# A change to a kernel

A Trainium2 kernel in Tile for eight cores. Each change is traced through the code before it is run; then its result is given, and at the end why.

## The inputs

From the reference program:

~~~python
D_MODEL = 2048
BATCH = 1
SEQ = 512
DEPTH = 1
GRID_W = 64
ROPE_THETA = 10000.0
RMS_EPS = 1e-6
Q_BLOCK = 128
N_HEADS_A = 8
N_KV_A = 2
HEAD_DIM_A = 128
GROUPS_A = N_HEADS_A // N_KV_A
N_HEADS_B = 8
Q_LORA = 512
KV_LORA = 512
NOPE_DIM_B = 128
ROPE_DIM_B = 64
V_DIM_B = 128
QK_DIM_B = NOPE_DIM_B + ROPE_DIM_B
D_FF = ((8 * D_MODEL // 3 + 255) // 256) * 256
PLE_DIM = 256
COL_SIZES = (
    N_HEADS_A * HEAD_DIM_A,
    N_KV_A * HEAD_DIM_A,
    N_KV_A * HEAD_DIM_A,
    Q_LORA,
    KV_LORA,
    ROPE_DIM_B,
    D_MODEL,
    D_MODEL,
)
IN_COLS = sum(COL_SIZES)
SPLITS = tuple(int(s) for s in np.cumsum(COL_SIZES)[:-1])
kernel_name = "hybrid_gqa_mla_gated_encoder_block"
_drawn_inputs = setup_float32
def setup_float32(seed: int = 0) -> dict:
    key = jax.random.key(0)
    ks = jax.random.split(key, 32)
    f32 = jnp.float32
    def w(k, shape, fan_in):
        return jax.random.normal(k, shape, f32) * (fan_in ** -0.5)
    def gain(k, n):
        return 1.0 + 0.02 * jax.random.normal(k, (DEPTH, n), f32)
    return {
        "x": jax.random.normal(ks[0], (BATCH, SEQ, D_MODEL), f32),
        "p": jax.random.normal(ks[1], (DEPTH, BATCH, SEQ, PLE_DIM), f32),
        "g_mix": gain(ks[2], D_MODEL),
        "w_in": w(ks[3], (DEPTH, D_MODEL, IN_COLS), D_MODEL),
        "q_norm_a": gain(ks[4], HEAD_DIM_A),
        "k_norm_a": gain(ks[5], HEAD_DIM_A),
        "q_a_norm": gain(ks[6], Q_LORA),
        "w_q_b": w(ks[7], (DEPTH, Q_LORA, N_HEADS_B * QK_DIM_B), Q_LORA),
        "kv_a_norm": gain(ks[8], KV_LORA),
        "w_kv_b": w(ks[9], (DEPTH, KV_LORA, N_HEADS_B * (NOPE_DIM_B + V_DIM_B)), KV_LORA),
        "w_a_out": w(ks[10], (DEPTH, N_HEADS_A * HEAD_DIM_A, D_MODEL), N_HEADS_A * HEAD_DIM_A),
        "w_b_out": w(ks[11], (DEPTH, N_HEADS_B * V_DIM_B, D_MODEL), N_HEADS_B * V_DIM_B),
        "w_o": w(ks[12], (DEPTH, D_MODEL, D_MODEL), D_MODEL),
        "g_ffn": gain(ks[13], D_MODEL),
        "w_gate_up": w(ks[14], (DEPTH, D_MODEL, 2 * D_FF), D_MODEL),
        "w_down": w(ks[15], (DEPTH, D_FF, D_MODEL), D_FF),
        "g_ple": gain(ks[16], D_MODEL),
        "w_ple_gate": w(ks[17], (DEPTH, D_MODEL, D_MODEL), D_MODEL),
        "w_ple_proj": w(ks[18], (DEPTH, PLE_DIM, D_MODEL), PLE_DIM),
        "g_ple_post": gain(ks[19], D_MODEL),
        "g_final": 1.0 + 0.02 * jax.random.normal(ks[20], (D_MODEL,), f32),
    }
def setup_float32(seed=0):
    import zlib
    import numpy as np
    out = dict(_drawn_inputs(seed))
    spreads = {}
    factors = {'g_mix': 8.0,
     'q_norm_a': 8.0,
     'k_norm_a': 8.0,
     'q_a_norm': 8.0,
     'kv_a_norm': 8.0,
     'g_ffn': 4.1,
     'g_ple': 64.0,
     'g_ple_post': 55.248,
     'g_final': 8.263}
    for name, (base, spread) in spreads.items():
        noise = np.random.default_rng([zlib.crc32(name.encode()), seed]).standard_normal(out[name].shape)
        drawn = base * np.exp(spread * noise) if base else spread * noise
        out[name] = __import__('jax').numpy.asarray(drawn.astype(out[name].dtype))
    for name, factor in factors.items():
        out[name] = (out[name] * factor).astype(out[name].dtype)
    return out
def setup_inputs():
    return {k: jnp.asarray(v).astype(jnp.bfloat16) for k, v in setup_float32(0).items()}
~~~

## The kernel

This version passes the check below.

~~~python
import numpy as np
import concourse.bass as bass
from concourse import mybir
from concourse.libnrt import PhysicalAddress, get_dma_mask_from_physical, logical_to_physical_core_id
F32 = mybir.dt.float32
BF = mybir.dt.bfloat16
F16 = mybir.dt.float16
FR = mybir.dt.float32r
ALU = mybir.AluOpType
ACT = mybir.ActivationFunctionType
AX = mybir.AxisListType
EPS = 1e-6
ALL = ("core_a", "core_b", "hbm")
def input_shard_spec():
    return {
        "w_q_b": (None, None, ALL),
        "w_kv_b": (None, None, ALL),
        "w_a_out": (None, None, ALL),
        "w_b_out": (None, None, ALL),
        "w_o": (None, None, ALL),
        "w_down": (None, None, ALL),
        "w_ple_gate": (None, None, ALL),
        "w_ple_proj": (None, None, ALL),
        "g_ffn": (None, ALL),
        "g_ple": (None, ALL),
        "g_ple_post": (None, ALL),
        "g_final": (ALL,),
    }
def rope_tables():
    row = np.repeat(np.arange(8, dtype=np.float32), 64)
    col = np.tile(np.arange(64, dtype=np.float32), 8)
    def cs(d):
        half = d // 2
        inv = (1.0 / (np.float32(10000.0) ** (np.arange(0, half, 2, dtype=np.float32) / half))).astype(np.float32)
        a = np.stack([row[:, None] * inv[None], col[:, None] * inv[None]], 1).astype(np.float32)
        return np.cos(a), np.sin(a)
    ca, sa = cs(128)
    cb, sn = cs(64)
    cbf = np.stack([cb, cb], 2).reshape(512, 64)
    sbf = np.stack([-sn, sn], 2).reshape(512, 64)
    t = np.concatenate([ca.reshape(512, 64), sa.reshape(512, 64), cbf, sbf], 1).astype(np.float32)
    return t.reshape(4, 128, 256).transpose(1, 0, 2).reshape(128, 1024).copy()
def kernel(tc, ins, outs):
    nc = tc.nc
    out = outs[0]
    G8 = [list(range(8))]
    V, A, T, P, SY = nc.vector, nc.scalar, nc.tensor, nc.gpsimd, nc.sync
    pid = nc.partition_id()
    rope_d = nc.inline_tensor(rope_tables(), name="rope_c")
    ET = mybir.EngineType
    sync_dep = lambda a, b, why: tc.add_manual_dep(
        a.ins, b.ins.name, mybir.DependencyInfo(mybir.DependencyClass.Sync, mybir.DependencyReason.DATA), reason=why
    )
    with (
        tc.sbuf_pool(name="main", bufs=1) as mp,
        tc.psum_pool(name="ps", bufs=8) as pp,
        tc.manual_schedule(engines={ET.PE, ET.Activation, ET.DVE, ET.Pool, ET.SP}),
    ):
        cnt = [0]
        wpool = [None]
        def sb(shape, dt, name, pool=None):
            return (pool or mp).tile(shape, dt, name=name)
        def wk(shape, dt, tag):
            cnt[0] += 1
            return wpool[0].tile(shape, dt, name=f"{tag}{cnt[0]}", tag=tag)
        def bank(shape, dt=F32):
            cnt[0] += 1
            return pp.tile(shape, dt, name=f"ps{cnt[0]}", tag="b")
        chain = []
        def load(dst, src, after=None, depth=2):
            i = SY.dma_start(dst, src)
            if len(chain) >= depth:
                sync_dep(i, chain[-depth], "load throttle")
            if after is not None:
                sync_dep(i, after, "load after exchange")
            chain.append(i)
            return i
        s1cm = tc.sbuf_pool(name="s1", bufs=1, side="right")
        s1 = s1cm.__enter__()
        w1cm = tc.sbuf_pool(name="w1", bufs=2, side="right")
        w1 = w1cm.__enter__()
        wpool[0] = w1
        s0cm = tc.sbuf_pool(name="s0", bufs=1)
        s0 = s0cm.__enter__()
        big = sb([128, 6 * 4096], F16, "big")
        off = [0]
        def carve(shape, dt):
            n = int(np.prod(shape[1:])) * mybir.dt.size(dt) // 2
            ap = big[:, off[0] : off[0] + n]
            off[0] += n
            assert off[0] <= 6 * 4096
            if dt != F16:
                ap = ap.bitcast(dt)
            return ap if len(shape) == 2 else ap.rearrange("p (a b) -> p a b", a=shape[1])
        wz = sb([128, 512], BF, "wz", s0)
        V.memset(wz[:], 0.0)
        actw = sb([128, 1], F32, "actw")
        xs = sb([128, 1024], BF, "xs", s0)
        xq = pid // 2
        xh = pid % 2
        identf = sb([128, 128], F32, "identf")
        grow = sb([16, 128], BF, "grow", s0)
        growl = sb([8, 128], BF, "growl", s0)
        rope = carve([128, 4, 256], F32)
        SY.dma_start(rope, rope_d[:, :].rearrange("p (t c) -> p t c", t=4))
        SY.dma_start(xs[:], ins["x"][0, bass.ds(xq * 128, 128), bass.ds(xh * 1024, 1024)])
        A.dma_start(grow[:], ins["g_mix"][0].rearrange("(a p) -> a p", p=128))
        A.dma_start(growl[0:4, :], ins["q_a_norm"][0].rearrange("(a p) -> a p", p=128))
        A.dma_start(growl[4:8, :], ins["kv_a_norm"][0].rearrange("(a p) -> a p", p=128))
        onesf = sb([128, 128], F32, "onesf")
        V.memset(onesf[:], 1.0)
        P.affine_select(identf[:], onesf[:], [[-1, 128]], ALU.is_equal, 0.0, base=0, channel_multiplier=1)
        A.activation(actw[:], wz[:, 0:1], ACT.Exp)
        gqk = sb([128, 2, 128], BF, "gqk", s1)
        warm = bank([128, 512])
        for _ in range(10):
            T.matmul(warm[:], wz[:, 0:128], wz[:], start=True, stop=True)
        win = ins["w_in"][0].rearrange("(k p) c -> p k c", p=128)
        wtq = sb([128, 16, 128], BF, "wtq", s0)
        wtk = sb([128, 16, 72], BF, "wtk", s0)
        wl = sb([128, 16, 128], BF, "wl", s0)
        wg = carve([128, 16, 512], BF)
        wgA = wg.rearrange("p (h k) c -> p h k c", h=2)
        winA = win.rearrange("p (h k) c -> p h k c", h=2)
        def load_wgA(q):
            return [(wgA[:, h, q * 4 : q * 4 + 4, 0:256], winA[:, h, q * 4 : q * 4 + 4, bass.ds(pid * 256 + 2624, 256)]) for h in range(2)]
        for d, src in load_wgA(0):
            SY.dma_start(d, src)
        wlA = wl[:].rearrange("p (h k) c -> p h k c", h=2)
        def load_wl(q):
            return [(wlA[:, h, q * 4 : q * 4 + 4, :], winA[:, h, q * 4 : q * 4 + 4, bass.ds(pid * 128 + 1536, 128)]) for h in range(2)]
        for d, src in load_wl(0):
            chain.append(SY.dma_start(d, src))
        xTp = [carve([128, 8, 256], F16) for _ in range(4)]
        xo = sb([128, 4, 256], BF, "xo")
        wq = sb([128, 4, 192], BF, "wq", s1)
        wkv = sb([128, 4, 256], BF, "wkv", s1)
        mhalf = sb([128, 16], F32, "mhalf")
        P.memset(mhalf[:], -0.5)
        grows = sb([128, 4, 256], BF, "grows")
        ringA = [sb([128, 4096], F16, f"ringA{h}") for h in range(2)]
        ringB = [sb([128, 4224], F16, "ringB0"), sb([128, 4608], F16, "ringB1")]
        rA = [ringA[q // 2][:, (q % 2) * 2048 : (q % 2) * 2048 + 2048].rearrange("p (s c) -> p s c", s=8) for q in range(4)]
        rB = [ringB[q // 2][:, (q % 2) * 2048 : (q % 2) * 2048 + 2048].rearrange("p (s c) -> p s c", s=8) for q in range(4)]
        lg = ringB[0][:].rearrange("p (s c) -> p s c", s=8)
        tmg = ringB[1][:].bitcast(F32).rearrange("p (s c) -> p s c", s=8)
        sst_shape = lambda i, q: (8, 2 if i == 2 else 1)
        sst = [[sb([128, *sst_shape(i, q)], F32, f"sst{i}{q}") for q in range(4)] for i in range(3)]
        sse_g = sb([128, 8, 4], F32, "sse_g")
        ssk_g = sb([128, 8, 4], F32, "ssk_g")
        actg = [[big[:, (h * 3 + g) * 4096 : (h * 3 + g + 1) * 4096].rearrange("p (s c) -> p s c", s=8) for g in range(3)] for h in range(2)]
        for q in range(4):
            V.memset(sst[2][q][:], 0.0)
        cc1 = tc.collective(
            replica_groups=G8,
            shared_outs=[sse_g[:], ringA[0][:], ringA[1][:], ringB[0][:], ringB[1][:]]
            + [a[:] for b in sst for a in b]
            + [ssk_g[:]]
            + [big[:, 6 * 4096 - 2 : 6 * 4096]],
            sems=48,
        )
        cc = cc1.__enter__()
        sems = list(cc.sems)
        def bcast(dst, src):
            s = sems.pop(0)
            if src.dtype == F16:
                dst, src = dst.bitcast(mybir.dt.uint16), src.bitcast(mybir.dt.uint16)
            inc = cc.remote_dma_broadcast_einops(dst, src, remote_sem=s, repeat="R p f -> S p R f")
            cc.wait_inc(s, inc, acquire=[dst])
        def send0(*pairs):
            s = sems.pop(0)
            for arm in tc.SwitchCoreId([ET.Pool], n=256):
                r = arm.logical % 8
                phys = [logical_to_physical_core_id(arm.logical - r + i, arm.node_id_4, trn_type="TRN2") for i in range(8)]
                masks = [get_dma_mask_from_physical(p, phys[0]) for p in phys]
                to = PhysicalAddress.from_phys(phys[0], node_id=arm.node_id_4)
                for dst, src in pairs:
                    cc.remote_dma(dst[:, r, :], src, remote_sem=s, pid=to.pnc, routing_id=to.rid, dma_engine_mask=masks[r])
                if r == 0:
                    cc.wait_inc(s, len(pairs) * sum(m.bit_count() for m in masks), acquire=[dst for dst, _ in pairs])
        onesr = sb([128, 128], FR, "onesr")
        V.tensor_copy(onesr[:], onesf[:])
        onesb = sb([128, 1], BF, "onesb")
        V.memset(onesb[:], 1.0)
        identb = sb([128, 128], BF, "identb")
        V.tensor_copy(identb[:], identf[:])
        ident = sb([128, 128], F16, "ident")
        V.tensor_copy(ident[:], identf[:])
        dg = sb([128, 4, 128], FR, "diag")
        def rstd(dst, ss, n, cols):
            P.tensor_scalar(dst, ss, 1.0 / n, EPS, op0=ALU.mult, op1=ALU.add)
            P.tensor_tensor(dst, dst, mhalf[:, 0:cols], op=ALU.pow)
        def row_diag(rcols, n):
            for t in range(n):
                V.tensor_scalar(dg[:, t, :], identf[:], rcols[:, t : t + 1], None, op0=ALU.mult)
        def row_bcast(dst, n):
            ps = bank([128, 512])
            T.matmul(ps[:, 0 : n * 128], onesr[:], dg[:, 0:n, :].rearrange("p t c -> p (t c)"), start=True, stop=True)
            A.copy(dst, ps[:, 0 : n * 128])
        gcol = sb([128, 24], F32, "gcol")
        glat = sb([128, 1], F32, "glat")
        gps = bank([128, 1024], BF)
        T.transpose(gps[:, 0:16], grow[:], identb[0:16, 0:16])
        V.tensor_copy(gcol[:, 0:16], gps[:, 0:16])
        ssx = sb([128, 4], F32, "ssx")
        tmq = sb([128, 4, 128], F32, "tmq", s1)
        tmo = sb([128, 4, 72], F32, "tmo", s1)
        sqa = sb([128, 256], F32, "sqa", s0)
        lps = bank([128, 512])
        gps01 = [bank([128, 512]) for _ in range(2)]
        gx = sb([128, 8], F32, "gx", s0)
        V.tensor_copy(gx[:], gcol[:, bass.ds(xh * 8, 8)])
        xsT = sb([128, 4, 256], F16, "xsT", s0)
        for j in range(4):
            ps = bank([128, 1024], BF)
            for i in range(2):
                T.transpose(ps[:, i * 128 : (i + 1) * 128], xs[:, (2 * j + i) * 128 : (2 * j + i + 1) * 128], identb[:])
            if j % 2 == 0:
                V.tensor_tensor(
                    xsT[:, j, :].rearrange("p (k c) -> p k c", k=2),
                    ps[:, 0:256].rearrange("p (k c) -> p k c", k=2),
                    gx[:, 2 * j : 2 * j + 2].unsqueeze(2).broadcast_to([128, 2, 128]),
                    op=ALU.mult,
                )
            else:
                for i in range(2):
                    ev = A.activation(xsT[:, j, i * 128 : (i + 1) * 128], ps[:, i * 128 : (i + 1) * 128], ACT.Copy, scale=gx[:, 2 * j + i : 2 * j + i + 1])
            bcast(xTp[j], xsT[:, j, :])
        for _ in range(12):
            T.matmul(warm[:], wz[:, 0:128], wz[:], start=True, stop=True)
        for d, src in load_wl(1):
            load(d, src, after=ev, depth=4)
        load(xo[:], ins["x"][0, :, bass.ds(pid * 256, 256)].rearrange("(t p) c -> p t c", p=128), depth=4)
        for i, n in enumerate(("q_norm_a", "k_norm_a")):
            SY.dma_start(gqk[:, i, :], ins[n][0:1, :].broadcast_to([128, 128]))
        load(wtk[:, :, 0:64], win[:, :, bass.ds(pid * 64 + 1024, 64)], depth=4)
        load(wtk[:, :, 64:72], win[:, :, bass.ds(pid * 8 + 2560, 8)], depth=4)
        for d, src in load_wgA(1):
            load(d, src, depth=4)
        wtqA = wtq[:].rearrange("p (h k) c -> p h k c", h=2)
        load(wtqA[:, 0], winA[:, 0, :, bass.ds(pid * 128, 128)], depth=4)
        xTv = [x.rearrange("p (t h) (i c) -> p t h i c", t=4, i=2) for x in xTp]
        def xrhs(k):
            return xTv[(k % 8) // 2][:, :, k // 8, k % 2, :]
        def xtile(k, t):
            return xTv[(k % 8) // 2][:, t, k // 8, k % 2, :]
        ks = [h * 8 + 2 * j + i for j in range(4) for h in range(2) for i in range(2)]
        def lat_mm(p):
            for k in ks[p * 4 : p * 4 + 4]:
                T.matmul(lps[:], wl[:, k, :], xrhs(k), start=(k == ks[0]), stop=(k == ks[-1]))
        def gate_mm(ps, g, k0, n):
            for k in ks[k0 : k0 + n]:
                T.matmul(ps[:], wg[:, k, g * 128 : (g + 1) * 128], xrhs(k), start=(k == ks[0]), stop=(k == ks[-1]))
        lout = sb([128, 528], F16, "lout", s1)
        sqz = sb([128, 512], BF, "sqz", s1)
        for p in range(4):
            if p < 2:
                gate_mm(gps01[0], 0, p * 4, 4)
                gate_mm(gps01[1], 1, p * 4, 4)
            lat_mm(p)
            if p == 0:
                T.transpose(gps[:, 16:24], growl[:], identb[0:8, 0:8])
                V.tensor_copy(gcol[:, 16:24], gps[:, 16:24])
                V.tensor_copy(glat[:], gcol[:, bass.ds(pid + 16, 1)])
        for t in range(4):
            V.tensor_tensor_reduce(
                out=sqa[:], in0=xo[:, t, :], in1=xo[:, t, :], scale=1.0, scalar=0.0, op0=ALU.mult, op1=ALU.add,
                accum_out=lout[:, 520 + 2 * t : 522 + 2 * t].bitcast(F32),
            )
        A.activation(lout[:, 0:512], lps[:], ACT.Copy, scale=glat[:])
        A.activation(sqz[:], lps[:], ACT.Square)
        def gate_chunks(g, n=4):
            ps = [gps01[g] if g < 2 else None]
            def mk(k0):
                def f():
                    if k0 == 0:
                        ps[0] = bank([128, 512])
                    gate_mm(ps[0], g, k0, n)
                return f
            def ev():
                z = wk([128, 512], F16, "gz")
                V.tensor_tensor(z[:], ps[0][:], RX[:], op=ALU.mult)
                A.activation(sig[:, g, :], z[:], ACT.Tanh, scale=0.5)
            return [mk(k0) for k0 in range(0, 16, n)], ev
        g0, g0e = gate_chunks(0)
        g1, g1e = gate_chunks(1)
        g2, g2e = gate_chunks(2)
        g3, g3e = gate_chunks(3, 2)
        def tm_group(dst, w, copy):
            ps = bank([128, 512])
            n = dst.shape[2]
            for t in range(4):
                for k in range(16):
                    T.matmul(ps[:, t * n : t * n + n], xtile(k, t), w[:, k, :], start=(k == 0), stop=(k == 15))
            copy(dst, ps[:, 0 : 4 * n].rearrange("p (t c) -> p t c", t=4))
        gn = sb([128, 2, 128], BF, "gn", s1)
        rpA = rope[:, :, 0:64].rearrange("p t (h d) -> p t h d", h=2)
        rpAs = rope[:, :, 64:128].rearrange("p t (h d) -> p t h d", h=2)
        ctB = rope[:, :, 128:192]
        stB = rope[:, :, 192:256]
        v5 = lambda a: a.rearrange("p t (h x d) -> p t h x d", h=2, x=2)
        ctA = [carve([128, 4, 128], F32) for _ in range(2)]
        stA = [carve([128, 4, 128], F32) for _ in range(2)]
        def tables_a(i, xs_=(0, 1)):
            for x in xs_:
                for h in range(2):
                    o = h * 64 + x * 32
                    oo = h * 64 + (1 - x) * 32
                    V.tensor_tensor(ctA[i][:, :, o : o + 32], rpA[:, :, h, :], gqk[:, i, o : o + 32].unsqueeze(1).broadcast_to([128, 4, 32]), op=ALU.mult)
                    gsrc = gn if x == 0 else gqk
                    V.tensor_tensor(stA[i][:, :, o : o + 32], rpAs[:, :, h, :], gsrc[:, i, oo : oo + 32].unsqueeze(1).broadcast_to([128, 4, 32]), op=ALU.mult)
        rx = sb([128, 4], F32, "rx")
        rx2 = sb([128, 4], F32, "rx2")
        ssp = bank([128, 512])
        for t in range(4):
            T.matmul(ssp[:, t : t + 1], sqz[:, t * 128 : (t + 1) * 128], onesb[:], start=True, stop=True)
        ev = V.tensor_copy(lout[:, 512:520].bitcast(F32), ssp[:, 0:4])
        bcast(lg, lout[:])
        load(wtqA[:, 1], winA[:, 1, :, bass.ds(pid * 128, 128)], after=ev, depth=4)
        load(wq[:], ins["w_q_b"][0].rearrange("(k p) c -> p k c", p=128), depth=4)
        tm_group(tmo[:], wtk, A.copy)
        for f in g0[2:]:
            f()
        ssko = sb([128, 4], F32, "ssko")
        ssjk = sb([128, 64], F32, "ssjk", s1)
        bcast(tmg, tmo[:].rearrange("p t c -> p (t c)"))
        sent = cc.last_trigger
        for t in range(4):
            ev = A.activation(ssjk[:], tmo[:, t, 0:64], ACT.Square, accum_out=ssko[:, t : t + 1])
            if t == 0:
                load(wkv[:], ins["w_kv_b"][0].rearrange("(k p) c -> p k c", p=128), after=ev, depth=4)
        bcast(ssk_g[:], ssko[:])
        V.tensor_scalar(gn[:], gqk[:], -1.0, None, op0=ALU.mult)
        tables_a(1)
        tables_a(0)
        psq = bank([128, 512])
        for h in range(2):
            if h == 1:
                g1[2]()
            for t in range(4):
                for k in range(h * 8, h * 8 + 8):
                    T.matmul(psq[:, t * 128 : t * 128 + 128], xtile(k, t), wtq[:, k, :], start=(k == 0 and t == 0), stop=(k == 15 and t == 3))
        A.copy(tmq[:], psq[:].rearrange("p (t c) -> p t c", t=4))
        ssl = sb([128, 2, 4], F32, "ssl")
        ssv = lg[:, :, 512:520].bitcast(F32).rearrange("p (a s) t -> p a t s", a=2)
        rl = sb([128, 2, 4], F32, "rl")
        sB = sb([128, 4], F32, "sB")
        nsB = sb([128, 4], F32, "nsB")
        rl8 = rl[:].rearrange("p a t -> p (a t)")
        def rx_chain():
            V.tensor_reduce(ssx[:], lg[:, :, 520:528].bitcast(F32).rearrange("p s t -> p t s"), axis=AX.X, op=ALU.add)
            V.tensor_reduce(ssl[:], ssv, axis=AX.X, op=ALU.add)
            rstd(rx[:], ssx[:], 2048, 4)
            P.tensor_tensor(rx2[:], rx[:], rx[:], op=ALU.mult)
            row_diag(rx, 4)
        def rl_chain():
            P.tensor_tensor(rl[:], ssl[:], rx2[:].unsqueeze(1).broadcast_to([128, 2, 4]), op=ALU.mult)
            rstd(rl8, rl8, 512, 8)
            P.tensor_tensor(rl[:], rl[:], rx[:].unsqueeze(1).broadcast_to([128, 2, 4]), op=ALU.mult)
            P.tensor_scalar(sB[:], rl[:, 0, :], 192.0**-0.5, None, op0=ALU.mult)
            P.tensor_scalar(nsB[:], rl[:, 0, :], -(192.0**-0.5), None, op0=ALU.mult)
        s0cm.__exit__(None, None, None)
        wgucm = tc.sbuf_pool(name="wgup", bufs=1)
        wgup = wgucm.__enter__()
        m1cm = tc.sbuf_pool(name="m1", bufs=1, reuse_waits="tile")
        m1 = m1cm.__enter__()
        wmcm = tc.sbuf_pool(name="wm", bufs=2, reuse_waits="tile")
        wm = wmcm.__enter__()
        wgu = [sb([128, 2, 16, 256], BF, f"wgu{i}", wgup) for i in range(2)]
        wpp = sb([128, 2, 256], BF, "wpp", m1)
        wa = sb([128, 8, 256], BF, "wa", m1)
        wb = sb([128, 8, 256], BF, "wb", m1)
        wo = sb([128, 16, 256], BF, "wo", m1)
        sig = sb([128, 4, 512], F16, "sig", m1)
        pin = sb([128, 4, 256], BF, "pin", s1)
        for q in range(2):
            load(wg[:, q * 8 : q * 8 + 8, 256:512], win[:, q * 8 : q * 8 + 8, bass.ds(pid * 256 + 4672, 256)], after=sent, depth=4)
        load(pin[:], ins["p"][0, 0].rearrange("(t p) c -> p t c", p=128), depth=4)
        load(wpp[:], ins["w_ple_proj"][0].rearrange("(k p) c -> p k c", p=128), depth=4)
        for i, n in enumerate(("g_ffn", "g_ple", "g_ple_post")):
            SY.dma_start(grows[:, i, :], ins[n][0:1, :].broadcast_to([128, 256]))
        SY.dma_start(grows[:, 3, :], ins["g_final"].rearrange("(o c) -> o c", o=1).broadcast_to([128, 256]))
        load(wa[:], ins["w_a_out"][0].rearrange("(k p) c -> p k c", p=128), depth=4)
        load(wb[:], ins["w_b_out"][0].rearrange("(k p) c -> p k c", p=128), depth=4)
        wov = ins["w_o"][0].rearrange("(k p) c -> p k c", p=128)
        for q in range(2):
            load(wo[:, q * 8 : q * 8 + 8, :], wov[:, q * 8 : q * 8 + 8, :], depth=4)
        wguv = ins["w_gate_up"][0].rearrange("(k p) c -> p k c", p=128)
        def load_gu(j, i, depth, after=None, qs=(0, 1)):
            for q in qs:
                load(wgu[j][:, i, q * 8 : q * 8 + 8, :], wguv[:, q * 8 : q * 8 + 8, bass.ds(pid * 704 + (i * 5632 + j * 256), 256)], depth=depth, after=after)
        load_gu(0, 0, 4)
        load_gu(0, 1, 4)
        load_gu(1, 0, 2)
        RX = sb([128, 512], F32, "RX", s1)
        def do_rope(E, dst, src, ct, st, t1, t2):
            E.tensor_tensor(t1, src, ct, op=ALU.mult)
            for x in range(2):
                E.tensor_tensor(v5(t2)[:, :, :, x, :], v5(src)[:, :, :, 1 - x, :], v5(st)[:, :, :, x, :], op=ALU.mult)
            E.tensor_tensor(dst, t1, t2, op=ALU.add)
        def transpose4(dst, src, d):
            ps = bank([128, 1024], F16)
            for t in range(4):
                T.transpose(ps[0:d, t * 128 : (t + 1) * 128], src[:, t, :], ident[:])
            A.copy(dst, ps[0:d, 0:512])
        def scale_chain(dst, ss, n):
            P.tensor_tensor(dst, ss, rx2[:], op=ALU.mult)
            rstd(dst, dst, n, 4)
            P.tensor_tensor(dst, dst, rx[:], op=ALU.mult)
        rp1 = carve([128, 4, 128], F32)
        rp2 = carve([128, 4, 128], F32)
        qr = sb([128, 4, 128], F16, "qr", s1)
        ssq = sb([128, 4], F32, "ssq")
        junk = sb([128, 128], F32, "junk", s1)
        for t in range(4):
            A.activation(junk[:], tmq[:, t, :], ACT.Square, accum_out=ssq[:, t : t + 1])
        sA = sb([128, 4], F32, "sA")
        nsA = sb([128, 4], F32, "nsA")
        rx_chain()
        rl_chain()
        do_rope(V, qr[:], tmq[:], ctA[0], stA[0], rp1, rp2)
        qTA = sb([128, 512], F16, "qTA", s1)
        kTA = sb([128, 512], F16, "kTA", s1)
        kpT = sb([64, 512], F16, "kpT", s1)
        qnT = sb([128, 512], F16, "qnT", s1)
        qpe = sb([128, 4, 64], F32, "qpe", s1)
        qpr = sb([128, 4, 64], F16, "qpr", s1)
        qpT = sb([64, 512], F16, "qpT", s1)
        kvB = sb([128, 4, 256], F16, "kvB", s1)
        knB = kvB[:, :, 0:128]
        vB = kvB[:, :, 128:256]
        knT = sb([128, 512], F16, "knT", s1)
        pr1 = sb([128, 4, 64], F32, "pr1", s1)
        pr2 = sb([128, 4, 64], F32, "pr2", s1)
        ps = bank([128, 4, 128])
        for t in range(4):
            for k in range(4):
                T.matmul(ps[:, t, 0:64], lg[:, k, t * 128 : (t + 1) * 128], wq[:, k, 128:192], start=(k == 0), stop=(k == 3))
        V.tensor_copy(qpe[:], ps[:, :, 0:64])
        ps = bank([128, 512])
        for k in range(4):
            T.matmul(ps[:], wq[:, k, 0:128], lg[:, k, 0:512], start=(k == 0), stop=(k == 3))
        A.copy(qnT[:], ps[:])
        for t2 in range(2):
            ps = bank([128, 2, 256])
            for t in range(2):
                tt = t2 * 2 + t
                for k in range(4):
                    T.matmul(ps[:, t, :], lg[:, 4 + k, tt * 128 : (tt + 1) * 128], wkv[:, k, :], start=(k == 0), stop=(k == 3))
            for t in range(2):
                tt = t2 * 2 + t
                A.activation(kvB[:, tt, :], ps[:, t, :], ACT.Copy, scale=rl[:, 1, tt : tt + 1])
        transpose4(qTA[:], qr, 128)
        row_bcast(RX[:], 4)
        tg = tmg.rearrange("p s (t c) -> p s t c", t=4)
        g4 = pid // 4
        kA = sb([128, 4, 128], F32, "kA", s1)
        ssk = sb([128, 4], F32, "ssk")
        rk = sb([128, 4], F32, "rk")
        V.tensor_reduce(ssk[:], ssk_g[:, bass.ds(g4 * 2, 2), :].rearrange("p s t -> p t s"), axis=AX.X, op=ALU.add)
        V.tensor_copy(kA[:].rearrange("p t (s c) -> p t s c", s=2), tg[:, bass.ds(g4 * 2, 2), :, 0:64].rearrange("p s t c -> p t s c"))
        scale_chain(rk[:], ssk[:], 128)
        scale_chain(sA[:], ssq[:], 128)
        P.tensor_scalar(nsA[:], sA[:], -(128.0**-0.5), None, op0=ALU.mult)
        P.tensor_scalar(sA[:], sA[:], 128.0**-0.5, None, op0=ALU.mult)
        do_rope(P, qpr[:], qpe[:], ctB, stB, pr1[:], pr2[:])
        kr = sb([128, 4, 128], F16, "kr", s1)
        krr = sb([128, 4, 64], F32, "krr", s1)
        kpr = sb([128, 4, 64], F16, "kpr", s1)
        vA = sb([128, 4, 128], F16, "vA", s1)
        do_rope(V, kA[:], kA[:], ctA[1], stA[1], rp1, rp2)
        V.tensor_tensor(kr[:], kA[:], rk[:].unsqueeze(2).broadcast_to([128, 4, 128]), op=ALU.mult)
        transpose4(knT[:], knB, 128)
        g1[3]()
        transpose4(kTA[:], kr, 128)
        g0e()
        V.tensor_copy(krr[:].rearrange("p t (s c) -> p t s c", s=8), tg[:, :, :, 64:72].rearrange("p s t c -> p t s c"))
        do_rope(V, krr[:], krr[:], ctB, stB, rp1[:, :, 0:64], rp2[:, :, 0:64])
        V.tensor_tensor(kpr[:], krr[:], rx[:].unsqueeze(2).broadcast_to([128, 4, 64]), op=ALU.mult)
        oout = [sb([128, 2, 128], F16, f"oout{q}", m1) for q in range(4)]
        units = [(0, 0), (0, 1), (0, 2), (1, 0), (1, 1), (0, 3), (1, 2), (1, 3)]
        st = [dict() for _ in units]
        pes = [sb([128, 512], F16, f"pe{i}", s1) for i in range(4)]
        ums = sb([128, 8], F32, "ums")
        unb = sb([128, 8], F32, "unb")
        urs = sb([128, 8], F32, "urs")
        def u_score(i):
            hd, qt = units[i]
            q0 = qt * 128
            ps = st[i]["ps"] = bank([128, 512])
            if hd == 0:
                T.matmul(ps[:], qTA[:, q0 : q0 + 128], kTA[:], start=True, stop=True)
            else:
                T.matmul(ps[:], qnT[:, q0 : q0 + 128], knT[:], start=True, stop=False)
                T.matmul(ps[:], qpT[:, q0 : q0 + 128], kpT[:], start=False, stop=True)
        def u_exp(i):
            hd, qt = units[i]
            s_, ns_ = (sA, nsA) if hd == 0 else (sB, nsB)
            ps, c = st[i]["ps"], slice(i, i + 1)
            V.reduce_max(ums[:, c], ps[:], axis=AX.X)
            V.tensor_tensor(unb[:, c], ums[:, c], ns_[:, qt : qt + 1], op=ALU.mult)
            A.activation(pes[i % 4][:], ps[:], ACT.Exp, bias=unb[:, c], scale=s_[:, qt : qt + 1], accum_out=urs[:, c])
        def u_dq(i):
            rc = wk([128, 1], F32, "rc")
            V.reciprocal(rc[:], urs[:, i : i + 1])
            dq = st[i]["dq"] = wk([128, 128], F16, "dq")
            V.tensor_scalar(dq[:], ident[:], rc[:], None, op0=ALU.mult)
        def u_transpose(i):
            dq = st[i]["dq"]
            ps = st[i]["pt_ps"] = bank([128, 4, 128])
            for k in range(4):
                T.matmul(ps[:, k, :], pes[i % 4][:, k * 128 : (k + 1) * 128], dq[:], start=True, stop=True)
        def u_ptcopy(i):
            pt = st[i]["pt"] = wk([128, 4, 128], F16, "pt")
            (V.tensor_copy if i == 7 else A.copy)(pt[:], st[i]["pt_ps"][:])
        def u_pv(i):
            hd, qt = units[i]
            po = bank([128, 512])
            v = vA if hd == 0 else vB
            for k in range(4):
                T.matmul(po[:, 0:128], v[:, k, :], st[i]["pt"][:, k, :], start=(k == 0), stop=(k == 3))
            A.copy(oout[qt][:, hd, :], po[:, 0:128])
            if hd == 1:
                bcast(rA[qt], oout[qt][:].rearrange("p h c -> p (h c)"))
        pT = sb([128, 2, 512], BF, "pT", s1)
        eg = sb([128, 4, 256], F32, "eg")
        esq = sb([128, 256], BF, "esq", s1)
        sse = sb([128, 4], F32, "sse")
        eps_ = []
        def e_transpose():
            for c in range(2):
                ps = bank([128, 1024], BF)
                for t in range(4):
                    T.transpose(ps[:, t * 128 : (t + 1) * 128], pin[:, t, c * 128 : (c + 1) * 128], identb[:])
                eps_.append(ps)
        def e_copy():
            for c in range(2):
                V.tensor_copy(pT[:, c, :], eps_[c][:, 0:512])
        epj = []
        def e_proj():
            for t in range(4):
                if t % 2 == 0:
                    epj.append(bank([128, 512]))
                for k in range(2):
                    T.matmul(epj[-1][:, (t % 2) * 256 : (t % 2) * 256 + 256], pT[:, k, t * 128 : (t + 1) * 128], wpp[:, k, :], start=(k == 0), stop=(k == 1))
        def e_ev():
            for t in range(4):
                ps = epj[t // 2][:, (t % 2) * 256 : (t % 2) * 256 + 256]
                A.activation(esq[:], ps, ACT.Square, accum_out=sse[:, t : t + 1])
                V.tensor_tensor(eg[:, t, :], ps, grows[:, 2, :], op=ALU.mult)
        g2[0]()
        u_score(0)
        u_score(1)
        u_exp(0)
        u_exp(1)
        g2[1]()
        transpose4(kpT[:], kpr, 64)
        transpose4(qpT[:], qpr, 64)
        for s in range(2):
            V.tensor_tensor(vA[:, :, s * 64 : s * 64 + 64], tg[:, bass.ds(g4 * 2 + (4 + s), 1), :, 0:64].rearrange("p s t c -> p (s t) c"), rx[:].unsqueeze(2).broadcast_to([128, 4, 64]), op=ALU.mult)
        u_score(2)
        u_dq(0)
        g2[2]()
        u_transpose(0)
        u_ptcopy(0)
        u_exp(2)
        u_dq(1)
        g1e()
        fillers = [[g2[3]], g3[0:2], g3[2:4], g3[4:6], [e_transpose, g3[6]], [g3[7]]]
        for i in range(6):
            if i + 3 < 8:
                u_score(i + 3)
            if i > 0:
                u_transpose(i)
                u_ptcopy(i)
            if i + 3 < 8:
                u_exp(i + 3)
            if i > 0:
                u_dq(i + 1)
            for f in fillers[i]:
                f()
            if i == 0:
                g2e()
            u_pv(i)
            if i == 4:
                e_copy()
        u_transpose(6)
        u_dq(7)
        u_transpose(7)
        u_ptcopy(6)
        u_ptcopy(7)
        e_proj()
        u_pv(6)
        u_pv(7)
        load_gu(1, 1, 2, cc.last_trigger, (0,))
        g3e()
        e_ev()
        wpool[0] = wm
        mout = [sb([128, 2, 128], F16, f"mout{q}", m1) for q in range(4)]
        h1 = sb([128, 4, 256], F32, "h1")
        hout = [sb([128, 256], F16, f"hout{q}") for q in range(4)]
        ssc = sb([128, 12], F32, "ssc")
        def merge(q):
            tok = slice(q * 128, q * 128 + 128)
            ps = bank([128, 2, 2, 128])
            for c in range(2):
                for i, w in enumerate((wa, wb)):
                    for r in range(8):
                        T.matmul(ps[:, c, i, :], w[:, r, c * 128 : (c + 1) * 128], rA[q][:, r, i * 128 : i * 128 + 128], start=(r == 0), stop=(r == 7))
            u1 = wk([128, 2, 128], F32, "mu1")
            V.scalar_tensor_tensor(u1[:], sig[:, 0:2, tok], 1.0, ps[:, :, 0, :], op0=ALU.add, op1=ALU.mult)
            u2 = wk([128, 2, 128], F32, "mu2")
            V.scalar_tensor_tensor(u2[:], sig[:, 2:4, tok], 1.0, ps[:, :, 1, :], op0=ALU.add, op1=ALU.mult)
            V.tensor_tensor(mout[q][:], u1[:], u2[:], op=ALU.add)
            bcast(rB[q], mout[q][:].rearrange("p c t -> p (c t)"))
        def send_h(stage, q, h, grow_i, ring):
            col = stage * 4 + q
            hg = wk([128, 256], F16, "hg")
            V.tensor_tensor(hg[:], h, grows[:, grow_i, :], op=ALU.mult)
            jk = wk([128, 256], BF, "hsq")
            A.activation(jk[:], h, ACT.Square, accum_out=ssc[:, col : col + 1])
            def pe():
                ps = bank([128, 1024], F16)
                for c in range(2):
                    T.transpose(ps[:, c * 128 : (c + 1) * 128], hg[:, c * 128 : (c + 1) * 128], ident[:])
                bcast(sst[stage][q][:], ssc[:, col : col + 1])
                V.tensor_copy(hout[q][:], ps[:, 0:256])
                bcast(ring, hout[q][:])
            return pe
        def wo_mm(q, mid=None):
            ps = bank([128, 512])
            for k in range(16):
                T.matmul(ps[:, 0:256], rB[q][:, k // 2, (k % 2) * 128 : (k % 2) * 128 + 128], wo[:, k, :], start=(k == 0), stop=(k == 15))
                if k == 9 and mid:
                    mid()
            V.scalar_tensor_tensor(h1[:, q, :], ps[:, 0:256], 0.5, xo[:, q, :], op0=ALU.mult, op1=ALU.add)
            return send_h(0, q, h1[:, q, :], 0, rA[q])
        nss = sb([128, 12], F32, "nss")
        nrr = sb([128, 12], F32, "nrr")
        nj = sb([128, 16], F32, "nj")
        def norm_ss(stage, q, m=1.0):
            col = stage * 4 + q
            w = sst_shape(stage, q)[1] * 8
            V.tensor_tensor_reduce(
                out=nj[:, 0:w], in0=sst[stage][q][:].rearrange("p s o -> p (s o)"), in1=onesf[:, 0:w], scale=m / 2048, scalar=m * EPS,
                op0=ALU.mult, op1=ALU.add, accum_out=nss[:, col : col + 1],
            )
        def norm_pow(stage, q, n=1):
            col = stage * 4 + q
            P.tensor_tensor(nrr[:, col : col + n], nss[:, col : col + n], mhalf[:, 0:n], op=ALU.pow)
        merge(0)
        merge(1)
        merge(2)
        bcast(sse_g[:], sse[:])
        merge(3)
        w1cm.__exit__(None, None, None)
        s1cm.__exit__(None, None, None)
        s2cm = tc.sbuf_pool(name="s2", bufs=1, side="right", reuse_waits="tile")
        s2 = s2cm.__enter__()
        wgu2 = sb([128, 16, 384], BF, "wgu2", s2)
        wdn = sb([128, 8, 5, 256], BF, "wdn", s2)
        wdn5 = sb([128, 4, 256], BF, "wdn5", s2)
        pe = wo_mm(0)
        pe = wo_mm(1, pe)
        pe = wo_mm(2, pe)
        pe = wo_mm(3, pe)
        norm_ss(0, 0)
        norm_ss(0, 1)
        norm_pow(0, 0, 2)
        row_diag(nrr[:, 0:2], 2)
        sset = sb([128, 4], F32, "sset")
        re = sb([128, 4], F32, "re")
        aout = [[None] * 3 for h in range(2)]
        def gu_w(j, i, k):
            if j < 4:
                return wgu[j // 2][:, i, k, (j % 2) * 128 : (j % 2) * 128 + 128]
            return wgu2[:, k, i * 128 : i * 128 + 128]
        def up_mm(hf, j, mid=None):
            hg = ringA[hf][:].rearrange("p (q s c) -> p q s c", q=2, s=8)
            ps = bank([128, 2, 2, 128])
            for i in range(2 if j < 5 else 1):
                for k in range(16):
                    w = gu_w(j, i, k) if j < 5 else wgu2[:, k, 256:384]
                    T.matmul(ps[:, i, :, :], w, hg[:, :, k // 2, (k % 2) * 128 : (k % 2) * 128 + 128], start=(k == 0), stop=(k == 15))
                    if mid and i == 0 and k == 9:
                        mid()
            return ps
        def up_ev(hf, j, ps, R):
            if j % 2 == 0:
                aout[hf][j // 2] = wk([128, 2, 256], F16, "aout")
            ao = aout[hf][j // 2]
            gu = wk([128, 2, 256], F32, "gu")
            if j < 5:
                n = 128
                V.tensor_tensor(gu[:], ps[:].rearrange("p i q t -> p i (q t)"), R[:].unsqueeze(1).broadcast_to([128, 2, 256]), op=ALU.mult)
            else:
                n = 64
                V.memset(ao[64:128, 1, :], 0.0)
                A.copy(gu[0:64, 1, :], ps[64:128, 0, :, :].rearrange("p q t -> p (q t)"))
                V.tensor_tensor(gu[0:64, 0, :], ps[0:64, 0, :, :].rearrange("p q t -> p (q t)"), R[0:64, :], op=ALU.mult)
                V.tensor_tensor(gu[0:64, 1, :], gu[0:64, 1, :], R[0:64, :], op=ALU.mult)
            th = wk([128, 256], F32, "th")
            A.activation(th[0:n], gu[0:n, 0, :], ACT.Tanh, scale=0.5)
            sg = wk([128, 256], F32, "sg")
            V.scalar_tensor_tensor(sg[0:n], th[0:n], 1.0, gu[0:n, 0, :], op0=ALU.add, op1=ALU.mult)
            V.tensor_tensor(ao[0:n, j % 2, :], sg[0:n], gu[0:n, 1, :], op=ALU.mult)
            if j % 2 == 1:
                bcast(actg[hf][j // 2], ao[:].rearrange("p j c -> p (j c)"))
        def pack5(hf):
            v = actg[hf][2].rearrange("p (i two) c -> p i two c", two=2)
            V.tensor_copy(v[64:128, :, 0, 256:512], v[0:64, :, 1, 256:512])
        R1 = [sb([128, 256], F32, f"R1{i}", s2) for i in range(2)]
        ps00 = up_mm(0, 0, pe)
        sent = cc.last_trigger
        row_bcast(R1[0][:], 2)
        load_gu(1, 1, 2, sent, (1,))
        for i in range(2):
            load(wgu2[:, :, i * 128 : i * 128 + 128], wguv[:, :, bass.ds(pid * 704 + (i * 5632 + 512), 128)], after=sent)
        for i in range(2):
            load(wgu2[:, :, 256 + i * 64 : 320 + i * 64], wguv[:, :, bass.ds(pid * 704 + (i * 5632 + 640), 64)])
        wdv = ins["w_down"][0].rearrange("(r f) c -> r f c", r=8)
        for r in range(8):
            load(wdn[:, r, :, :], wdv[r, 0:640].rearrange("(j p) c -> p j c", p=128))
        wd2 = wdv.rearrange("(i two) f c -> two f i c", two=2)
        for o in range(2):
            load(wdn5[o * 64 : o * 64 + 64, :, :], wd2[o, 640:704, :, :])
        wmcm.__exit__(None, None, None)
        m1cm.__exit__(None, None, None)
        s3cm = tc.sbuf_pool(name="s3", bufs=1)
        s3 = s3cm.__enter__()
        w2cm = tc.sbuf_pool(name="w2", bufs=2)
        w2 = w2cm.__enter__()
        wpool[0] = w2
        for hf in range(2):
            for j in range(6):
                ps = ps00 if hf == 0 and j == 0 else up_mm(hf, j)
                if hf == 1 and j == 0:
                    row_bcast(R1[1][:], 2)
                up_ev(hf, j, ps, R1[hf])
                if hf == 0 and j == 1:
                    norm_ss(0, 2)
                    norm_ss(0, 3)
                    norm_pow(0, 2, 2)
                if hf == 0 and j == 2:
                    row_diag(nrr[:, 2:4], 2)
                    V.tensor_reduce(sset[:], sse_g[:].rearrange("p s t -> p t s"), axis=AX.X, op=ALU.add)
                    rstd(re[:], sset[:], 2048, 4)
                    V.tensor_scalar(re[:], re[:], 0.5, None, op0=ALU.mult)
                if hf == 1 and j == 1:
                    pack5(0)
        wpg = sb([128, 16, 256], BF, "wpg", s3)
        load(wpg[:], ins["w_ple_gate"][0].rearrange("(k p) c -> p k c", p=128))
        h2 = sb([128, 4, 256], F32, "h2", s3)
        fout = [sb([128, 256], F16, f"fout{q}", s3) for q in range(4)]
        eg2 = sb([128, 4, 256], F16, "eg2", s3)
        wsum = sb([128, 4, 256], F16, "wsum", s3)
        for t in range(4):
            V.tensor_scalar(eg2[:, t, :], eg[:, t, :], re[:, t : t + 1], None, op0=ALU.mult)
        def ffn_down(q, mid=None):
            hf, t0 = q // 2, (q % 2) * 128
            ps = bank([128, 512])
            for j in range(5):
                for r in range(8):
                    o = (j % 2) * 256 + t0
                    T.matmul(ps[:, 0:256], actg[hf][j // 2][:, r, o : o + 128], wdn[:, r, j, :], start=(j == 0 and r == 0), stop=False)
                if j == 1 and mid:
                    mid()
            for i in range(4):
                T.matmul(ps[:, 0:256], actg[hf][2][:, 2 * i, 256 + t0 : 256 + t0 + 128], wdn5[:, i, :], start=False, stop=(i == 3))
            V.scalar_tensor_tensor(h2[:, q, :], ps[:, 0:256], 0.5, h1[:, q, :], op0=ALU.mult, op1=ALU.add)
            pe = send_h(1, q, h2[:, q, :], 1, rB[q])
            V.tensor_tensor(wsum[:, q, :], h2[:, q, :], eg2[:, q, :], op=ALU.add)
            return pe
        def ple_half(q, c):
            ps = bank([128, 512])
            for k in range(16):
                T.matmul(ps[:, 0:128], rB[q][:, k // 2, (k % 2) * 128 : (k % 2) * 128 + 128], wpg[:, k, c * 128 : c * 128 + 128], start=(k == 0), stop=(k == 15))
            return ps
        s3q = [sb([128, 2], F32, f"s3q{q}", s3) for q in range(4)]
        h3s = [sb([128, 256], F16, f"h3s{q}", s3) for q in range(4)]
        def ple_ev_half(q, c, ps, h3):
            x = slice(c * 128, c * 128 + 128)
            th = wk([128, 128], F16, "thh")
            A.activation(th[:], ps[:, 0:128], ACT.Tanh, scale=nrr[:, 4 + q : 5 + q])
            u = wk([128, 128], F16, "uh")
            V.tensor_tensor(u[:], th[:], eg2[:, q, x], op=ALU.mult)
            V.tensor_tensor(h3[:, x], u[:], wsum[:, q, x], op=ALU.add)
            V.tensor_tensor(fout[q][:, x], h3[:, x], grows[:, 3, x], op=ALU.mult)
            def sq():
                jk = wk([128, 128], F32, "hsqh")
                if c == 1:
                    A.activation(jk[:], h3[:, x], ACT.Square, accum_out=s3q[q][:, c : c + 1])
                else:
                    V.tensor_tensor_reduce(out=jk[:], in0=h3[:, x], in1=h3[:, x], scale=1.0, scalar=0.0, op0=ALU.mult, op1=ALU.add, accum_out=s3q[q][:, c : c + 1])
            return sq
        sqs = {}
        def ple_a(q, mid=None):
            ps = ple_half(q, 0)
            if mid:
                mid()
            sqs[q] = ple_ev_half(q, 0, ps, h3s[q])
        def ple_b(q, then=None):
            if q == 3:
                sqs[q]()
            sq = ple_ev_half(q, 1, ple_half(q, 1), h3s[q])
            if then:
                then()
            if q < 3:
                sqs[q]()
            sq()
            send0((rA[q], fout[q][:]), (sst[2][q][:], s3q[q][:]))
        def half_r(q):
            norm_ss(1, q, 4.0)
            norm_pow(1, q)
        def final_norm(q):
            norm_ss(2, q)
            norm_pow(2, q)
        fo = [big[:, q * 2048 : q * 2048 + 2048].bitcast(BF).rearrange("p (r c) -> p r c", r=8) for q in range(4)]
        def final(q, r0, r1, on_act=False):
            d, x, r = fo[q][:, r0:r1, :], rA[q][:, r0:r1, :], nrr[:, 8 + q : 9 + q]
            if on_act:
                A.activation(d, x, ACT.Copy, scale=r)
            else:
                V.tensor_scalar(d, x, r, None, op0=ALU.mult)
            SY.dma_start(out[0, q * 128 : q * 128 + 128, r0 * 256 : r1 * 256], d.rearrange("p r c -> p (r c)"))
        pe = ffn_down(0)
        for q in range(1, 4):
            pe = ffn_down(q, pe)
            if q == 1:
                pack5(1)
            if q == 2:
                half_r(0)
        half_r(1)
        ple_a(0, pe)
        ple_b(0)
        half_r(2)
        half_r(3)
        ple_a(1)
        ple_b(1)
        final_norm(0)
        ple_a(2)
        ple_b(2, lambda: final(0, 0, 3, on_act=True))
        final(0, 3, 8)
        norm_ss(2, 1)
        norm_pow(2, 1)
        ple_a(3)
        ple_b(3, lambda: final(1, 0, 2, on_act=True))
        final(1, 2, 8)
        final_norm(2)
        final(2, 0, 5)
        final(2, 5, 8, on_act=True)
        final_norm(3)
        final(3, 0, 3)
        final(3, 6, 8, on_act=True)
        final(3, 3, 6)
        cc1.__exit__(None, None, None)
        w2cm.__exit__(None, None, None)
        s3cm.__exit__(None, None, None)
        s2cm.__exit__(None, None, None)
        wgucm.__exit__(None, None, None)
~~~

## The check

Each version is built for the chip and then run in the instruction-level simulator with its race detector on. The run must end, and the outputs must be finite and agree with the reference within bounds. A version can fail by a data race, a semaphore race, a deadlock, NaN or inf, wrong values, a read of memory that it has not written, or a refusal by the build. The simulator fills memory that was never written with NaN and refuses most reads of bytes that still belong to an earlier tile. Tile gives a tile its slot at its first write; tiles of one tag take their slots in the order in which the code first writes them, while other ready work may be reordered; a deadlock over slots is found when the kernel is built. The race detector takes semaphore waits and drains, with what follows from them, as order. Queue order serves between TensorE's matmuls and transposes, except in the row-tile case below; on another engine it does not order a compute instruction's write after an earlier compute instruction's read, whatever the distance. It also counts as data races, when nothing orders them, two engines on one PSUM bank and 32-partition quadrant, reads included; two matmuls from different row tiles of one tiling mode into one bank and quadrant; and two Pool instructions in which different Q7 cores both read or both write the same 16 partitions, the cores being counted from each operand's start partition. A wait on an engine's compute instruction covers its earlier compute instructions. Most reads of SBUF or PSUM bytes last written under another tensor's name are refused, padding included.

## Change 1, to the kernel above

~~~diff
--- before.py
+++ after.py
@@ -238,7 +238,8 @@
         for d, src in load_wgA(1):
             load(d, src, depth=4)
         wtqA = wtq[:].rearrange("p (h k) c -> p h k c", h=2)
-        load(wtqA[:, 0], winA[:, 0, :, bass.ds(pid * 128, 128)], depth=4)
+        for h in range(2):
+            load(wtqA[:, h], winA[:, h, :, bass.ds(pid * 128, 128)], depth=5)
         xTv = [x.rearrange("p (t h) (i c) -> p t h i c", t=4, i=2) for x in xTp]
         def xrhs(k):
             return xTv[(k % 8) // 2][:, :, k // 8, k % 2, :]
@@ -316,8 +317,7 @@
             T.matmul(ssp[:, t : t + 1], sqz[:, t * 128 : (t + 1) * 128], onesb[:], start=True, stop=True)
         ev = V.tensor_copy(lout[:, 512:520].bitcast(F32), ssp[:, 0:4])
         bcast(lg, lout[:])
-        load(wtqA[:, 1], winA[:, 1, :, bass.ds(pid * 128, 128)], after=ev, depth=4)
-        load(wq[:], ins["w_q_b"][0].rearrange("(k p) c -> p k c", p=128), depth=4)
+        load(wq[:], ins["w_q_b"][0].rearrange("(k p) c -> p k c", p=128), after=ev, depth=5)
         tm_group(tmo[:], wtk, A.copy)
         for f in g0[2:]:
             f()
@@ -335,8 +335,6 @@
         tables_a(0)
         psq = bank([128, 512])
         for h in range(2):
-            if h == 1:
-                g1[2]()
             for t in range(4):
                 for k in range(h * 8, h * 8 + 8):
                     T.matmul(psq[:, t * 128 : t * 128 + 128], xtile(k, t), wtq[:, k, :], start=(k == 0 and t == 0), stop=(k == 15 and t == 3))
@@ -436,11 +434,13 @@
         for t in range(4):
             for k in range(4):
                 T.matmul(ps[:, t, 0:64], lg[:, k, t * 128 : (t + 1) * 128], wq[:, k, 128:192], start=(k == 0), stop=(k == 3))
-        V.tensor_copy(qpe[:], ps[:, :, 0:64])
+        psq = ps
         ps = bank([128, 512])
         for k in range(4):
             T.matmul(ps[:], wq[:, k, 0:128], lg[:, k, 0:512], start=(k == 0), stop=(k == 3))
         A.copy(qnT[:], ps[:])
+        g1[2]()
+        g1[3]()
         for t2 in range(2):
             ps = bank([128, 2, 256])
             for t in range(2):
@@ -459,19 +459,19 @@
         rk = sb([128, 4], F32, "rk")
         V.tensor_reduce(ssk[:], ssk_g[:, bass.ds(g4 * 2, 2), :].rearrange("p s t -> p t s"), axis=AX.X, op=ALU.add)
         V.tensor_copy(kA[:].rearrange("p t (s c) -> p t s c", s=2), tg[:, bass.ds(g4 * 2, 2), :, 0:64].rearrange("p s t c -> p t s c"))
+        scale_chain(sA[:], ssq[:], 128)
         scale_chain(rk[:], ssk[:], 128)
-        scale_chain(sA[:], ssq[:], 128)
         P.tensor_scalar(nsA[:], sA[:], -(128.0**-0.5), None, op0=ALU.mult)
         P.tensor_scalar(sA[:], sA[:], 128.0**-0.5, None, op0=ALU.mult)
-        do_rope(P, qpr[:], qpe[:], ctB, stB, pr1[:], pr2[:])
         kr = sb([128, 4, 128], F16, "kr", s1)
         krr = sb([128, 4, 64], F32, "krr", s1)
         kpr = sb([128, 4, 64], F16, "kpr", s1)
         vA = sb([128, 4, 128], F16, "vA", s1)
         do_rope(V, kA[:], kA[:], ctA[1], stA[1], rp1, rp2)
         V.tensor_tensor(kr[:], kA[:], rk[:].unsqueeze(2).broadcast_to([128, 4, 128]), op=ALU.mult)
+        V.tensor_copy(qpe[:], psq[:, :, 0:64])
+        do_rope(P, qpr[:], qpe[:], ctB, stB, pr1[:], pr2[:])
         transpose4(knT[:], knB, 128)
-        g1[3]()
         transpose4(kTA[:], kr, 128)
         g0e()
         V.tensor_copy(krr[:].rearrange("p t (s c) -> p t s c", s=8), tg[:, :, :, 64:72].rearrange("p s t c -> p t s c"))
~~~

### Trace

1. The hunks, in order.
 - Hunk 1 loads both halves of `wtq` in a loop of two DMAs at `depth=5`.
 - Hunk 2 drops the late `wtqA[:, 1]` load. The `wq` load takes `after=ev` and `depth=5`.
 - Hunk 3 removes `g1[2]()` from inside the `psq` loop.
 - Hunk 4 binds `psq = ps` in place of copying `qpe`, and issues `g1[2]()` and `g1[3]()` after the `qnT` copy (bank `gps01[1]`).
 - Hunk 5 swaps the two `scale_chain` calls and moves the `qpe` copy and the Pool rope below `kr`. The old `g1[3]()` goes.

2. Loads. Before hunk 1 `chain` holds two `load_wl(0)`, two `load_wl(1)`, `xo`, two `wtk`, two `wgA(1)`: nine entries. `wtq` h=0 waits on `chain[-5]` = `xo`; h=1 waits on the first `wtk` load; `wq` waits on the second. All are earlier DMAs on the SP queue, so no wait points forward. The halves fill k 0..7 and 8..15 of `wtq`, which is the whole of what the `psq` matmuls read. `wtq` is an `s0` tile with no earlier writer in the printed code, so dropping `after=ev` from its second half exposes no older reader.

3. Which waits go with the removed load? It carried `after=ev`, and later SP loads stood behind it. `wq` now carries the same `after=ev`, where `ev` is the `V.tensor_copy` into `lout[:, 512:520]`. That copy needs `ssp` and `sqz`, hence `wl` and `xT`, none of which is loaded behind `wq`. No cycle. `chain` still ends wtq0, wtq1, wq, so the `wkv` load sees the same predecessors.

4. Gate accumulation. `gps01[1]` receives k positions 0..7 in the `p < 2` loop, then `g1[2]` (8..11) and `g1[3]` (12..15). The indices are unchanged, start falls only at `ks[0]`, stop at `ks[-1]`. Neither closure has `k0 == 0`, so neither allocates a bank. `g1e` still comes after both. Weights are `wg` columns 128..255, while the second gate load writes 256..511. `xT` in `big` is read by `g2` and `g3` later still, so the later overwriting of `big` meets no newly late reader.

5. Does splitting out `g1[2]` hurt the `psq` group? Its start is only at k=0, t=0, clearing the bank's bits once; other columns then overwrite and later k accumulate, by the Trainium skill's PSUM page. The removed matmuls went to another bank. Unaffected.

6. The name `psq`. The projection bank is consumed by `A.copy(tmq[:], psq[:]...)` before the rebinding. The new `psq` is the `[128, 4, 128]` bank, and the next `ps = bank(...)` rebinds only `ps`. The delayed copy reads `psq[:, :, 0:64]`, exactly the columns the four groups wrote. Right bytes, right name.

7. Bank pressure: can holding that bank deadlock eight slots? At the hold, `gps01[0]`, `gps01[1]` and the `qpe` bank are live: three. Then come `qnT`, two `kvB` banks, the `qTA` transpose, the `RX` bank: five, totalling eight even if none has drained. The next, for `knT`, needs one freed.
 - ScalarE drains `qnT`, `kvB` (scale `rl`), `qTA`, `RX` in that order; these need `rl` from Pool, `qr` and `dg` from VectorE, all issued earlier.
 - The `qpe` copy on VectorE follows `kA`'s rope and `kr`, which need `rk` from Pool and the `tmg` and `ssk_g` exchanges, sent long before.
 
 Nothing there waits on `knT` or `kTA`, so even if `knT` took the `qpe` slot it would get it.

8. Pool and VectorE order. Pool runs sA, rk, nsA, sA rescale, then the rope of `qpe`. VectorE's `kr` waits for `rk`, which stands before the Pool rope that waits for VectorE. `scale_chain(rk[:], ssk[:], 128)` precedes the rope, so this is no ring. `ssk` is reduced on VectorE above `kr`, and `ssq` on ScalarE above the `qnT` copy, so the swap adds no missing producer. `nsA` still reads `sA` before its rescale.

9. Rope operands. `qpe` is SBUF, so Pool touches no PSUM. VectorE uses `rp1`, `rp2`; Pool uses `pr1`, `pr2`. `ctB`, `stB` are only read by both. `qpr` is finished before `transpose4(qpT[:], qpr, 64)` through tracked dependencies, and `qpT` reaches scores only in hd=1 units, the first being `u_score(3)` after that transpose.

10. Bank conflict: while VectorE reads the held bank, PE is in other slots, since the bank is not released before its last reader. No new tile, so no space change.

11. Weighing: the riskiest new access is the late read of the held bank. It is closed by VectorE's copy depending only on earlier `rk` and `kA` work, and by five remaining slots covering everything through `RX`. The lane bookkeeping of one extra DMA in flight is not printed, a small residue. The forecast is a pass.

Verdict before the run: it passes the check (chance of passing: 87 in 100).

### Result

The version passed the check.

## Why change 1 passed

A near version read memory that it had not written, or went out of bounds:

~~~text
concourse.bass_interp.WorkerFailure: Worker process crashed during simulation: 4 (exit code 1), 5 (exit code 1), 6 (exit code 1), 7 (exit code 1), 8 (exit code 1)
Worker 4 raised RuntimeError: Attempt to read data for sbuf tensor qpe_554 (id: 83) accessed memory that's uninitialized
(The other workers' errors are in this exception's `raised`, and on stderr.)
~~~

From that version to this one:

~~~diff
--- before.py
+++ after.py
@@ -464,5 +464,4 @@
         P.tensor_scalar(nsA[:], sA[:], -(128.0**-0.5), None, op0=ALU.mult)
         P.tensor_scalar(sA[:], sA[:], 128.0**-0.5, None, op0=ALU.mult)
-        do_rope(P, qpr[:], qpe[:], ctB, stB, pr1[:], pr2[:])
         kr = sb([128, 4, 128], F16, "kr", s1)
         krr = sb([128, 4, 64], F32, "krr", s1)
@@ -471,6 +470,7 @@
         do_rope(V, kA[:], kA[:], ctA[1], stA[1], rp1, rp2)
         V.tensor_tensor(kr[:], kA[:], rk[:].unsqueeze(2).broadcast_to([128, 4, 128]), op=ALU.mult)
+        V.tensor_copy(qpe[:], psq[:, :, 0:64])
+        do_rope(P, qpr[:], qpe[:], ctB, stB, pr1[:], pr2[:])
         transpose4(knT[:], knB, 128)
-        V.tensor_copy(qpe[:], psq[:, :, 0:64])
         transpose4(kTA[:], kr, 128)
         g0e()
~~~

The change could most easily have broken where `qpe` is filled. The passing kernel copied it straight after its matmuls. Here only `psq = ps` stays there, and `V.tensor_copy(qpe[:], psq[:, :, 0:64])` stands after `kr`, directly before `do_rope(P, qpr[:], qpe[:], ctB, stB, pr1[:], pr2[:])`. The copy therefore precedes the rope in the code, so the rope's reads depend on it.

In the near version the rope stood before `kr` and the copy after `transpose4(knT[:], knB, 128)`. Dependencies come from the accesses in the order written, so the rope had no earlier writer to wait for. Its message names that tile: `qpe_554` "accessed memory that's uninitialized". The tile has no other writer. The message does not name the reading instruction, but the Pool rope is the only reader of `qpe` in the code.

The late copy also holds its PSUM bank longer. On VectorE the copy stands behind `kr`, which needs `kA`, `rk` and work issued earlier, none of it behind `knT` or `kTA`. `scale_chain(rk[:], ssk[:], 128)` stays ahead of the rope on Pool, so VectorE and Pool do not wait on each other in a ring.

The deciding rule, a tile is written before the code reads it, comes from the check's text and the near version's message.

The trace in hindsight. The forecast was right. Step 8 decided it: the rope is queued after `rk` and waits for VectorE's copy of `qpe`, which step 1 places with the rope below `kr`; step 6 fixed which bank `psq` names.

Step 9's "the first being `u_score(3)`" holds on recount: `units` begins `(0, 0), (0, 1), (0, 2), (1, 0)`, so index 3 is the first with hd=1. Step 7's eight banks also recount: two gate banks, `psq`, `qnT`, two for `kvB`, `qTA`, `RX`. Step 3's `chain` order holds as well.

The pass settles the bank doubt of step 7 and the DMA throttle doubt in step 11, for the simulator; no chip run is shown.

To carry over. When a PSUM evacuation is moved later, check that it still stands in the code before every reader of its destination, and that nothing it waits for is queued behind that reader or needs the bank it holds.
